# A change to a kernel

A Trainium2 kernel in Tile. Each change is traced through the code before it is run; then its result is given, and at the end why.

## The inputs

From the reference program:

~~~python
D_MODEL = 1024
BATCH = 1
SEQ = 2048
DEPTH = 2
HEAD_DIM = 64
ATTN_W = D_MODEL // 2
N_Q_HEADS = ATTN_W // HEAD_DIM
N_KV_HEADS = N_Q_HEADS // 4
GQA_GROUP = N_Q_HEADS // N_KV_HEADS
KV_W = N_KV_HEADS * HEAD_DIM
CONV_W = D_MODEL // 4
CONV_HEADS = CONV_W // HEAD_DIM
CONV_K = 3
FFT_W = D_MODEL // 4
FFT_GROUP_DIM = 64
FFT_GROUPS = FFT_W // FFT_GROUP_DIM
MIX_W = ATTN_W + CONV_W + FFT_W
IN_SIZES = (ATTN_W, KV_W, KV_W, ATTN_W, CONV_W, CONV_W, CONV_W, CONV_W, FFT_W, FFT_W)
IN_W = sum(IN_SIZES)
GRID_W = 64
ROPE_THETA = 10000.0
ROPE_HALF = HEAD_DIM // 2
Q_BLOCK = 128
RMS_EPS = 1e-6
LN_EPS = 1e-5
DEEPNORM_ALPHA = (2 * DEPTH) ** 0.25
DEEPNORM_BETA = (8 * DEPTH) ** -0.25
ADA_SCALE = 0.1
kernel_name = "hybrid_parallel_heads_deepnorm_encoder"
_drawn_inputs = setup_inputs
def setup_inputs(seed: int = 0) -> dict:
    key = jax.random.key(seed)
    ks = jax.random.split(key, 12)
    f32 = jnp.float32
    x = jax.random.normal(ks[0], (BATCH, SEQ, D_MODEL), f32)
    c = jax.random.normal(ks[1], (BATCH, D_MODEL), f32)
    w_ada = jax.random.normal(ks[2], (DEPTH, D_MODEL, 3 * D_MODEL), f32) * (D_MODEL ** -0.5) * ADA_SCALE
    b_ada = jax.random.normal(ks[3], (DEPTH, 3 * D_MODEL), f32) * 0.01
    w_in = jax.random.normal(ks[4], (DEPTH, D_MODEL, IN_W), f32) * (D_MODEL ** -0.5)
    q_gain = 1.0 + 0.05 * jax.random.normal(ks[5], (DEPTH, HEAD_DIM), f32)
    k_gain = 1.0 + 0.05 * jax.random.normal(ks[6], (DEPTH, HEAD_DIM), f32)
    conv_w = jax.random.normal(ks[7], (DEPTH, CONV_K, CONV_W), f32) * (CONV_K ** -0.5)
    f_mix = jax.random.normal(ks[8], (DEPTH, FFT_GROUPS, FFT_GROUP_DIM, FFT_GROUP_DIM), f32) * (FFT_GROUP_DIM ** -0.5)
    w_out = jax.random.normal(ks[9], (DEPTH, MIX_W, D_MODEL), f32) * (MIX_W ** -0.5) * DEEPNORM_BETA
    ln_g = 1.0 + 0.05 * jax.random.normal(ks[10], (DEPTH, D_MODEL), f32)
    ln_b = 0.01 * jax.random.normal(ks[11], (DEPTH, D_MODEL), f32)
    return {"x": x, "c": c, "w_ada": w_ada, "b_ada": b_ada, "w_in": w_in,
            "q_gain": q_gain, "k_gain": k_gain, "conv_w": conv_w, "f_mix": f_mix,
            "w_out": w_out, "ln_g": ln_g, "ln_b": ln_b}
def setup_inputs(seed=0):
    import zlib
    import numpy as np
    out = dict(_drawn_inputs(seed))
    spreads = {}
    factors = {'b_ada': 8.0, 'q_gain': 8.0, 'k_gain': 8.0, 'ln_b': 3.952}
    for name, (base, spread) in spreads.items():
        noise = np.random.default_rng([zlib.crc32(name.encode()), seed]).standard_normal(out[name].shape)
        drawn = base * np.exp(spread * noise) if base else spread * noise
        out[name] = __import__('jax').numpy.asarray(drawn.astype(out[name].dtype))
    for name, factor in factors.items():
        out[name] = (out[name] * factor).astype(out[name].dtype)
    return out
~~~

## The kernel

This version passes the check below. Parts that the changes do not touch are left out, as marked.

~~~python
import numpy as np
import concourse.bass as bass
import concourse.tile as tile
from concourse import mybir
from concourse.masks import make_identity
F32 = mybir.dt.float32
F32R = mybir.dt.float32r
AF = mybir.ActivationFunctionType
ALU = mybir.AluOpType
AX = mybir.AxisListType
P = 128
D = 1024
S = 2048
DEPTH = 2
NB = D // P
HD = 64
CH = 512
NCH = S // CH
NKT = S // P
NPAIR = 4
ALPHA = (2 * DEPTH) ** 0.25
LN_EPS = 1e-5
RMS_EPS = 1e-6
HALF_CH = NCH // 2
COL_Q0, COL_Q1, COL_KV = 0, 256, 512
COL_GA0, COL_GA1 = 768, 1024
COL_CU, COL_CB, COL_CC, COL_GC = 1280, 1536, 1792, 2048
COL_FU, COL_GF = 2304, 2560
class Trunk:
    def __init__(self, tc, ctx, args):
        self.tc = tc
        self.nc = tc.nc
        (self.x, self.c, self.w_ada, self.b_ada, self.w_in, self.q_gain, self.k_gain,
         self.conv_w, self.f_mix, self.w_out, self.ln_g, self.ln_b,
         self.k_cos, self.k_sin, self.k_dft, self.k_cdft, self.out) = args
        self.n = 0
        pool = lambda name, **kw: ctx.enter_context(tc.tile_pool(name=name, bufs=1, **kw))
        self.sb = pool("sb")
        self.ps = pool("ps", space=bass.MemoryType.PSUM)
        self.dr = pool("dr", space=bass.MemoryType.DRAM)
    BUFS = dict(H=32, KK=16, V=4, WR=5, WH=4, WL=4, TAB=8, XA=4, HS=2, EV=5, QS=4)
    PBUFS = dict(A=3, B=2, C=2, D=1)
    def t(self, tag, shape, dt=F32, bufs=None):
        self.n += 1
        return self.sb.tile(shape, dt, tag=tag, name=f"{tag}_{self.n}", bufs=bufs or self.BUFS[tag])
    def p(self, tag, shape=(P, CH)):
        self.n += 1
        return self.ps.tile(list(shape), F32, tag=tag, name=f"ps{tag}_{self.n}", bufs=self.PBUFS[tag])
    def const(self, name, shape, dt=F32):
        return self.sb.tile(shape, dt, tag=name, name=name, bufs=1)
    def dram(self, name, shape):
        return self.dr.tile(shape, F32, tag=name, name=name, bufs=1)
    def small(self, tag, shape, dt=F32, bufs=4):
        self.n += 1
        return self.sb.tile(shape, dt, tag=tag, name=f"{tag}_{self.n}", bufs=bufs)
    def setup(self):
        nc = self.nc
        self.ident = self.const("ident", [P, P])
        make_identity(nc, self.ident)
        self.mhalf = self.const("mhalf", [P, 8])
        nc.gpsimd.memset(self.mhalf, -0.5)
        self.ones = self.const("ones", [P, HD])
        nc.gpsimd.memset(self.ones, 1.0)
        self.alt = self.const("alt", [P, CH])
        nc.gpsimd.memset(self.alt[:, 0:CH:2], 1.0)
        nc.gpsimd.memset(self.alt[:, 1:CH:2], -1.0)
        self.cT = self.const("cT", [P, NB])
        nc.sync.dma_start(self.cT, self.c[0].rearrange("(b p) -> p b", p=P))
        self.crep = self.t("TAB", [P, NB, 32])
        nc.vector.tensor_copy(self.crep, self.cT.unsqueeze(2).to_broadcast([P, NB, 32]))
        self.qs = [[self.dram(f"qs{c}_{r}", [P, 4, P]) for r in range(NPAIR)] for c in range(NCH)]
        self.ga = [[self.dram(f"ga{b}_{c}", [P, CH]) for c in range(NCH)] for b in range(4)]
        self.gf = [[self.dram(f"gf{b}_{c}", [P, CH]) for c in range(NCH)] for b in range(2)]
        self.us = [[self.dram(f"us{b}_{c}", [P, CH]) for c in range(NCH)] for b in range(2)]
        self.yc = [[self.dram(f"yc{b}_{c}", [P, CH]) for c in range(NCH)] for b in range(2)]
        self.yf = [[self.dram(f"yf{b}_{c}", [P, CH]) for c in range(NCH)] for b in range(2)]
        self.gd = [self.dram(f"gd{l}", [D]) for l in range(DEPTH)]
        self.rs_dram = [self.dram(f"rs{i}", [2 * CH]) for i in range(2)]
        self.rc_dram = [self.dram(f"rc{i}", [2 * CH]) for i in range(2)]
        self.mods = {}
        self.bg = []
        self.later = []
        self.x1 = [self.dram(f"x1_{s}", [P, D]) for s in range(NKT)]
    def rsqrt(self, out, var, scale, eps, n):
        nc = self.nc
        nc.gpsimd.tensor_scalar(out, var, scale, eps, ALU.mult, ALU.add)
        nc.gpsimd.tensor_tensor(out, out, self.mhalf[:, 0:n], ALU.pow)
    def split(self, hi, lo, src, lo_eng=None, act=False):
        nc = self.nc
        if act:
            nc.scalar.activation(hi, src, AF.Copy)
        else:
            nc.vector.tensor_copy(hi, src)
        (lo_eng or nc.vector).tensor_tensor(lo, src, hi.bitcast(F32), ALU.subtract)
    def mod_start(self, l):
        nc = self.nc
        self.mods[l] = mod = self.small("mod", [P, 3 * NB], bufs=2)
        nc.sync.dma_start(mod, self.b_ada[l].rearrange("(b p) -> p b", p=P))
        nc.vector.tensor_scalar(mod[:, NB:], mod[:, NB:], 1.0, None, ALU.add)
    def mod_first(self, g):
        nc = self.nc
        ps = self.p("A", (P, P))
        for b in range(NB):
            w = self.t("H", [P, CH])
            nc.sync.dma_start(w, self.w_ada[0, b * P:(b + 1) * P, g * CH:(g + 1) * CH])
            for j in range(4):
                nc.tensor.matmul(ps[32 * j:32 * j + 32, :], self.crep[:, b, :], w[:, j * P:(j + 1) * P],
                                 start=(b == 0), stop=(b == NB - 1))
        self.mod_add(0, g, ps)
    def mod_add(self, l, g, ps):
        nc = self.nc
        rows = self.t("HS", [P, P])
        nc.scalar.activation(rows, ps, AF.Copy)
        pc = self.p("D", (P, P))
        nc.tensor.transpose(out=pc, in_=rows, identity=self.ident)
        m = self.mods[l][:, 4 * g:4 * g + 4]
        nc.vector.tensor_tensor(m, m, pc[:, 0:P:32], ALU.add)
    def mod_group(self, l, g, tag="WR"):
        nc = self.nc
        acc = self.t("HS", [P, CH])
        for b in range(NB):
            w = self.t(tag, [P, CH])
            nc.sync.dma_start(w, self.w_ada[l, b * P:(b + 1) * P, g * CH:(g + 1) * CH])
            if b == 0:
                nc.vector.tensor_scalar(acc, w, self.cT[:, 0:1], None, ALU.mult)
            else:
                nc.vector.scalar_tensor_tensor(acc, w, self.cT[:, b:b + 1], acc, ALU.mult, ALU.add)
        ps = self.p("D", (P, P))
        for j in range(4):
            nc.tensor.matmul(ps[32 * j:32 * j + 32, :], self.ones[:, 0:32], acc[:, j * P:(j + 1) * P], start=True, stop=True)
        self.mod_add(l, g, ps)
        if g == 5:
            nc.sync.dma_start(self.gd[l].rearrange("(b p) -> p b", p=P), self.mods[l][:, 2 * NB:])
    def row_stats(self, mv, halves):
        nc = self.nc
        st = self.small("bst", [P, 2, 6])
        for k in range(2):
            nc.vector.bn_stats(out=st[:, k, :], in_=halves[k])
        nc.vector.bn_aggr(out=mv, in_=st)
    X1_TAGS = ("WH", "WH", "WL", "WL")
    def h_norm(self, l, ch, tags=("XA",) * 4):
        nc = self.nc
        xs = []
        mv = self.small("hmv", [P, 4, 2], bufs=2)
        for s in range(4):
            si = ch * 4 + s
            src = self.x[0, si * P:(si + 1) * P, :] if l == 0 else self.x1[si]
            if tags == "KK":
                x2 = [self.t("KK", [P, CH]) for _ in range(2)]
                for k in range(2):
                    nc.sync.dma_start(x2[k], src[:, k * CH:(k + 1) * CH])
            else:
                xt = self.t(tags[s], [P, D])
                nc.sync.dma_start(xt, src)
                x2 = [xt[:, 0:CH], xt[:, CH:]]
            self.row_stats(mv[:, s, :], x2)
            xs.append(x2)
        rs = self.small("hrs", [P, 4], bufs=2)
        self.rsqrt(rs, mv[:, :, 1], 1.0, LN_EPS, 4)
        for s in range(4):
            for k in range(2):
                nc.vector.tensor_scalar(xs[s][k], xs[s][k], mv[:, s, 0:1], rs[:, s:s + 1], ALU.subtract, ALU.mult)
        return xs
    LO_POOL = ()
    H_ACT = (1, 3, 5, 7)
    W_ACT = (True, True)
    def h_trans(self, l, xs):
# ... lines 168 to 170 left out
        for b in range(NB):
            ps = self.p("C")
            for s in range(4):
                nc.tensor.transpose(out=ps[:, s * P:(s + 1) * P], in_=xs[s][b // 4][:, (b % 4) * P:(b % 4 + 1) * P], identity=self.ident)
            hf = self.t("HS", [P, CH])
            nc.scalar.activation(hf, ps, AF.Identity, bias=mod[:, b:b + 1], scale=mod[:, NB + b:NB + b + 1])
            hi = self.t("H", [P, CH], F32R)
            lo = self.t("H", [P, CH], F32R)
            self.split(hi, lo, hf, nc.gpsimd if b in self.LO_POOL else None, b in self.H_ACT)
            his.append(hi)
            los.append(lo)
        return his, los
    def load_w(self, l, col, nperm):
        nc = self.nc
        his, los = [], []
        for k in range(2):
            hi = self.t("WH", [P, 4, 256], F32R)
            lo = self.t("WL", [P, 4, 256], F32R)
            for j in range(2):
                raw = self.t("WR", [P, 2, 256])
                r0 = (k * 4 + j * 2) * P
                nc.sync.dma_start(raw, self.w_in[l, r0:r0 + 2 * P, col:col + 256].rearrange("(b p) n -> p b n", p=P))
                if nperm:
                    for bs in ([slice(0, 2)] if nperm == 256 else [slice(0, 1), slice(1, 2)]):
                        src = raw[:, bs, 0:nperm].rearrange("p b (h a j i) -> p (b h) j a i", a=2, j=2, i=16)
                        ds = slice(2 * j + bs.start, 2 * j + bs.stop)
                        dh = hi[:, ds, 0:nperm].rearrange("p b (h j a i) -> p (b h) j a i", a=2, j=2, i=16)
                        dl = lo[:, ds, 0:nperm].rearrange("p b (h j a i) -> p (b h) j a i", a=2, j=2, i=16)
                        for jj in range(2):
                            self.split(dh[:, :, jj], dl[:, :, jj], src[:, :, jj], self.W_LO(nc), self.W_ACT[0])
                if nperm < 256:
                    self.split(hi[:, 2 * j:2 * j + 2, nperm:], lo[:, 2 * j:2 * j + 2, nperm:], raw[:, :, nperm:], None, self.W_ACT[1])
            his.append(hi)
            los.append(lo)
        return his, los
    LATER = 2
    acc_tags = "AAABB"
    def acc_tag(self):
        self.acc_i = getattr(self, "acc_i", 0) + 1
        return self.acc_tags[self.acc_i % len(self.acc_tags)]
    def tok_group(self, l, col, nperm, hs, half, fn, w=None, late=None):
        nc = self.nc
        wh, wl = w or self.load_w(l, col, nperm)
        for sp in range(4 * HALF_CH // 2):
            if sp == 2 and late:
                late()
            ps = self.p(self.acc_tag(), (P, 2, 256))
            for s2 in range(2):
                s = sp * 2 + s2
                hh, hl = hs[s // 4]
                sl = slice((s % 4) * P, (s % 4 + 1) * P)
                for b in range(NB):
                    w1, w2 = wh[b // 4][:, b % 4, :], wl[b // 4][:, b % 4, :]
                    nc.tensor.matmul(ps[:, s2, :], hh[b][:, sl], w1, start=(b == 0), stop=False)
                    nc.tensor.matmul(ps[:, s2, :], hh[b][:, sl], w2, start=False, stop=False)
                    nc.tensor.matmul(ps[:, s2, :], hl[b][:, sl], w1, start=False, stop=(b == NB - 1))
            if len(self.later) >= self.LATER:
                self.later.pop(0)()
            fn(ps, half * 8 + sp * 2)
        if col != COL_KV:
            while self.later:
                self.later.pop(0)()
    def chan_group(self, l, col, hs, half, fn, by_chunk=False, also=None):
        nc = self.nc
        wh, wl = self.load_w(l, col, 0)
        for i in range(2 * HALF_CH):
# ... lines 237 to 240 left out
            for b in range(NB):
                w1, w2 = wh[b // 4][:, b % 4, cs], wl[b // 4][:, b % 4, cs]
                nc.tensor.matmul(ps, w1, hh[b], start=(b == 0), stop=False)
                nc.tensor.matmul(ps, w1, hl[b], start=False, stop=False)
                nc.tensor.matmul(ps, w2, hh[b], start=False, stop=(b == NB - 1))
            fn(ps, ct, half * HALF_CH + c2)
            if also:
                also()
    def rope_tables(self, l, half):
# ... lines 250 to 256 left out
        for name, gain in (("gq", self.q_gain), ("gk", self.k_gain)):
            g = self.small(name, [P, HD], bufs=1)
            nc.sync.dma_start(g, gain[l].partition_broadcast(P))
            gp = g.rearrange("p (a j i) -> p j a i", a=2, j=2)
            cg = self.t("TAB", [P, 8, HD])
            sg = self.t("TAB", [P, 8, HD])
            for j in range(2):
                bc = lambda jj: gp[:, jj].unsqueeze(1).to_broadcast([P, 8, 2, 16])
                nc.vector.tensor_tensor(v(cg, j), v(cos, j), bc(j), ALU.mult)
                nc.vector.tensor_tensor(v(sg, j), v(sin, j), bc(1 - j), ALU.mult)
            res.append((cg, sg))
        return res
    ROPE_ADD = staticmethod(lambda nc: nc.vector)
    ROPE_MUL = staticmethod(lambda nc: nc.vector)
    W_LO = staticmethod(lambda nc: nc.vector)
    def norm_rope(self, dst, ps, nh, tabs, s8):
        nc = self.nc
        cg, sg = tabs
        W = nh * HD
        sq = self.t("QS", [P, 2, W])
        nc.scalar.activation(sq, ps, AF.Square)
        r = self.small("rq", [P, 2 * nh])
        nc.vector.tensor_reduce(out=r, in_=sq.rearrange("p s (h d) -> p (s h) d", d=HD), axis=AX.X, op=ALU.add)
        self.rsqrt(r, r, 1.0 / HD, RMS_EPS, 2 * nh)
        v4 = lambda t: t.rearrange("p s (h d) -> p s h d", d=HD)
        tb = lambda t: t[:, s8:s8 + 2, :].unsqueeze(2).to_broadcast([P, 2, nh, HD])
        nc.vector.tensor_tensor(v4(dst), v4(ps), tb(cg), ALU.mult)
        t2 = sq
        for j in range(2):
            o = slice(j * 32, j * 32 + 32)
            i = slice((1 - j) * 32, (1 - j) * 32 + 32)
            nc.vector.tensor_tensor(v4(t2)[:, :, :, o], v4(ps)[:, :, :, i],
                                    sg[:, s8:s8 + 2, o].unsqueeze(2).to_broadcast([P, 2, nh, 32]), ALU.mult)
        self.ROPE_ADD(nc).tensor_tensor(dst, dst, t2, ALU.add)
        d3 = dst.rearrange("p s (h d) -> p (s h) d", d=HD)
        self.ROPE_MUL(nc).tensor_tensor(d3, d3, r.unsqueeze(2).to_broadcast([P, 2 * nh, HD]), ALU.mult)
    def do_q(self, l, grp, tabs):
        def fn(ps, s0):
            nc = self.nc
            qn = self.t("QS", [P, 2, 256])
            self.norm_rope(qn, ps, 4, tabs, s0 % 8)
            for r in range(2):
                nc.sync.dma_start(self.qs[s0 // 4][grp * 2 + r][:, s0 % 4:s0 % 4 + 2, :], qn[:, :, r * P:(r + 1) * P])
        return fn
    def do_kv(self, l, tabs):
        def fn(ps, s0):
            nc = self.nc
            ch, s = s0 // 4, s0 % 4
            if s == 0:
                self.V[ch] = self.t("V", [P, 4, P])
                for kv in range(2):
                    self.kk1[kv][ch] = self.t("KK", [P, CH], F32R)
                    self.kk2[kv][ch] = self.t("KK", [P, CH], F32R)
            nc.scalar.activation(self.V[ch][:, s:s + 2, :], ps[:, :, P:], AF.Copy)
            kn = self.t("QS", [P, 2, P])
            self.norm_rope(kn, ps[:, :, 0:P], 2, tabs, s0 % 8)
            kh = self.t("EV", [P, 2, 2, P], F32R)
            kl = self.t("TAB", [P, 2, 2, HD + 1], F32R)
            khf, klf = kh.bitcast(F32), kl.bitcast(F32)
            k4 = kn.rearrange("p s (h d) -> p s h d", d=HD)
            nc.vector.tensor_copy(kh[:, :, :, 0:HD], k4)
            nc.vector.tensor_copy(kh[:, :, :, HD:], k4)
            nc.vector.tensor_tensor(kl[:, :, :, 0:HD], k4, khf[:, :, :, 0:HD], ALU.subtract)
            nc.vector.tensor_copy(kl[:, :, :, HD:], self.ones[:, 0:4].rearrange("p (a b) -> p a b", a=2).unsqueeze(3))
            self.later.append(lambda: k_trans(ch, slice(s * P, s * P + 2 * P), khf, klf))
        def k_trans(ch, sl, khf, klf):
            nc = self.nc
            for src, dst, m in ((khf, self.kk1, P), (klf, self.kk2, HD + 1)):
                pt = self.p("D", (P, 2, 2, P))
                for kv in range(2):
                    for s2 in range(2):
                        nc.tensor.transpose(out=pt[0:m, kv, s2, :], in_=src[:, s2, kv, :], identity=self.ident)
                for kv in range(2):
                    nc.scalar.activation(dst[kv][ch][0:m, sl], pt[0:m, kv].rearrange("p a b -> p (a b)"), AF.Copy)
        return fn
    def spill(self, dst, func):
        def fn(ps, ct, ch):
            nc = self.nc
            e = self.t("EV", [P, CH])
            nc.scalar.activation(e, ps, func)
            nc.sync.dma_start(dst[ct][ch], e)
        return fn
    def conv_groups(self, l, hs, half):
        nc = self.nc
        if half == 0:
            self.cw = self.small("cw", [P, 2, 3], bufs=2)
            for ct in range(2):
                nc.sync.dma_start(self.cw[:, ct, :], self.conv_w[l, :, ct * P:(ct + 1) * P].rearrange("k p -> p k"))
            self.cedge = self.small("cedge", [P, 2, 3], bufs=2)
        cw, edge = self.cw, self.cedge
        w = lambda ct, k: cw[:, ct, k:k + 1]
        m, t = {}, {}
        def cu(ps, ct, ch):
            m[ct, ch] = self.t("EV", [P, CH])
            nc.scalar.activation(m[ct, ch], ps, AF.Copy)
        def cc(ps, ct, ch):
            mm = m[ct, ch]
            nc.vector.tensor_tensor(mm, ps, mm, ALU.mult)
            t[ct, ch] = tt = self.t("QS", [P, CH])
            nc.vector.tensor_scalar(tt, mm, w(ct, 1), None, ALU.mult)
            stt = nc.vector.scalar_tensor_tensor
            stt(tt[:, 1:], mm[:, 0:CH - 1], w(ct, 0), tt[:, 1:], ALU.mult, ALU.add)
            stt(tt[:, 0:CH - 1], mm[:, 1:], w(ct, 2), tt[:, 0:CH - 1], ALU.mult, ALU.add)
            if ch % HALF_CH:
                pm, pt = m[ct, ch - 1], t[ct, ch - 1]
                stt(tt[:, 0:1], pm[:, CH - 1:CH], w(ct, 0), tt[:, 0:1], ALU.mult, ALU.add)
                stt(pt[:, CH - 1:CH], mm[:, 0:1], w(ct, 2), pt[:, CH - 1:CH], ALU.mult, ALU.add)
            elif ch:
                stt(tt[:, 0:1], edge[:, ct, 0:1], w(ct, 0), tt[:, 0:1], ALU.mult, ALU.add)
                fix = self.small("cfix", [P, 1])
                stt(fix, mm[:, 0:1], w(ct, 2), edge[:, ct, 1:2], ALU.mult, ALU.add)
                nc.vector.tensor_tensor(fix, fix, edge[:, ct, 2:3], ALU.mult)
# ... lines 369 to 371 left out
        def gc(ps, ct, ch):
            s = self.t("EV", [P, CH])
            nc.scalar.activation(s, ps, AF.Silu)
            m[ct, ch] = s
        def cb(ps, ct, ch):
            s = m[ct, ch]
            nc.vector.tensor_tensor(s, ps, s, ALU.mult)
            tt = t[ct, ch]
            last = ch == HALF_CH - 1
            if last:
                nc.vector.tensor_copy(edge[:, ct, 1:2], tt[:, CH - 1:CH])
                nc.vector.tensor_copy(edge[:, ct, 2:3], s[:, CH - 1:CH])
            nc.vector.tensor_tensor(s, s, tt, ALU.mult)
            n = CH - 1 if last else CH
            nc.sync.dma_start(self.yc[ct][ch][:, 0:n], s[:, 0:n])
# ... lines 387 to 390 left out
    def in_proj(self, l, h0, xs, pre):
        self.V = [None] * NCH
        self.kk1 = [[None] * NCH for _ in range(2)]
        self.kk2 = [[None] * NCH for _ in range(2)]
        for half in range(2):
            hs = [h0]
# ... lines 397 to 399 left out
            (tq, tk), w = pre
            self.tok_group(l, COL_KV, P, hs, half, self.do_kv(l, tk), w, lambda: hs.append(self.h_trans(l, xs)))
            self.tok_group(l, COL_Q0, 256, hs, half, self.do_q(l, 0, tq))
            self.tok_group(l, COL_Q1, 256, hs, half, self.do_q(l, 1, tq))
            self.mod_bg(l, half)
            self.chan_group(l, COL_FU, hs, half, self.spill(self.us, AF.Copy))
            self.mod_bg(l, half)
            self.conv_groups(l, hs, half)
# ... lines 408 to 410 left out
            if half == 0:
                self.chan_group(l, COL_GA0, hs, half, self.spill(self.ga[0:2], AF.Silu))
                xs2 = self.h_norm(l, HALF_CH)
                xs3 = self.h_norm(l, HALF_CH + 1, "KK")
                self.chan_group(l, COL_GA1, hs, half, self.spill(self.ga[2:4], AF.Silu), by_chunk=True)
                h0 = self.h_trans(l, xs2)
            else:
# ... lines 418 to 426 left out
    def mod_bg(self, l, half):
        if self.modq:
            self.mod_group(*self.modq.pop(0))
# ... lines 430 to 447 left out
    def fourier(self, l):
# ... lines 449 to 452 left out
        for b in range(2):
# ... lines 454 to 469 left out
            A = []
            folds = []
            sp2 = self.small("sp2", [P, 2], bufs=2)
            for k, (a0, a1, op) in enumerate(((E0, E1, ALU.add), (O0, O1, ALU.subtract),
                                              (E0, E1, ALU.subtract), (O0, O1, ALU.add))):
                f = self.t("H", [P, CH])
                tt(f[:, 1:], a0[:, 1:], rev(a1), op)
# ... lines 477 to 480 left out
                elif k == 2:
                    tt(f[:, 0:1], u[0][:, 0:1], u[2][:, 0:1], ALU.subtract)
                else:
                    nc.vector.tensor_copy(f[:, 0:1], O1[:, 0:1])
                folds.append(f)
                yield
            nc.vector.tensor_copy(sp2[:, 0:1], E1[:, 0:1])
            tmp = self.t("HS", [P, CH])
            tt(tmp, folds[0], self.alt, ALU.mult)
            nc.vector.tensor_reduce(out=sp2[:, 1:2], in_=tmp, axis=AX.X, op=ALU.add)
            tt(sp2[:, 1:2], sp2[:, 1:2], E1[:, 0:1], ALU.add)
            yield
            for k, f in enumerate(folds):
                ps = self.p("C", (P, 4, P))
                for s in range(4):
                    nc.tensor.matmul(ps[:, s, :], f[:, s * P:(s + 1) * P], cm[k % 2][b], start=True, stop=True)
                af = self.t("HS", [P, 4, P])
                nc.scalar.activation(af, ps, AF.Copy)
                yield
                hi = self.t("H", [P, 4, P], F32R)
                lo = self.t("H", [P, 4, P], F32R)
                self.split(hi, lo, af)
                A.append((hi, lo))
            y = [self.t("H", [P, CH]) for _ in range(NCH)]
            for par in range(2):
                for q in range(2):
# ... lines 507 to 509 left out
                    for s in range(4):
# ... lines 511 to 514 left out
                        self.split(th, tl, raw)
                        tabs.append((th, tl))
                        yield
                    yield
                    if k == 0:
                        pp = self.p("D", (P, 2))
                        nc.tensor.matmul(pp, cm[0][b], sp2, start=True, stop=True)
                        so = self.small("so", [P, 2], bufs=2)
                        nc.vector.tensor_copy(so, pp)
                    acc = self.p("C")
                    for s in range(4):
                        th, tl = tabs[s]
                        nc.tensor.matmul(acc, ah[:, s, :], th, start=(s == 0), stop=False)
                        nc.tensor.matmul(acc, ah[:, s, :], tl, start=False, stop=False)
                        nc.tensor.matmul(acc, al[:, s, :], th, start=False, stop=(s == 3))
                    if q == 0:
                        yv = self.t("HS", [P, CH])
                        if par == 0:
                            nc.vector.scalar_tensor_tensor(yv, self.alt, so[:, 0:1], acc, ALU.mult, ALU.add)
                        else:
                            nc.scalar.activation(yv, acc, AF.Copy)
                        yield
                for i in range(2):
                    j0 = 256 * i
                    tt(y[i][:, par:CH:2], yv[:, j0:j0 + 256], acc[:, j0:j0 + 256], ALU.add)
                for ja, jb in self.mirror_runs(par, 1 - par, CH):
                    c, o = divmod(S - 2 * ja - par, CH)
                    end = o - 2 * (jb - ja)
                    tt(y[c][:, o:(end if end >= 0 else None):-2], yv[:, ja:jb], acc[:, ja:jb], ALU.subtract)
                if par == 0:
                    nc.vector.tensor_copy(y[2][:, 0:1], so[:, 1:2])
                yield
            for c in range(NCH):
                g = self.t("EV", [P, CH])
                nc.sync.dma_start(g, self.gf[b][c])
                tt(y[c], y[c], g, ALU.mult)
                nc.sync.dma_start(self.yf[b][c], y[c])
                yield
    @staticmethod
    def mirror_runs(par, ja, jb):
        runs = []
        j = ja
        while j < jb:
            c = (S - 2 * j - par) // CH
            k = j
            while k < jb and (S - 2 * k - par) // CH == c:
                k += 1
            runs.append((j, k))
            j = k
        return runs
    LEAD = 4
    def q_load(self, u):
        nc = self.nc
        qr = self.t("EV", [P, 4, P])
        nc.sync.dma_start(qr, self.qs[u["ch"]][u["pr"]])
        if u is self.units[0]:
            qts = [self.t("QS", [P, 4, 2 * HD + 1], F32R) for _ in range(2)]
        else:
            pair = self.t("WL", [P, 2, 4, 2 * HD + 1], F32R)
            qts = [pair[:, 0], pair[:, 1]]
        u["qt"] = qts
        u["qq1"], u["qq2"], u["mx"] = [], [], []
        for h in range(2):
            src = qr[:, :, h * HD:(h + 1) * HD]
            nc.vector.tensor_copy(qts[h][:, :, HD:2 * HD], src)
            nc.vector.tensor_tensor(qts[h][:, :, 0:HD], src, qts[h].bitcast(F32)[:, :, HD:2 * HD], ALU.subtract)
    def q_trans(self, u, h):
        nc = self.nc
        ps = self.p("D")
        for s in range(4):
            nc.tensor.transpose(out=ps[:, s * P:(s + 1) * P], in_=u["qt"][h].bitcast(F32)[:, s, 0:P], identity=self.ident)
        q1 = self.t("TAB", [P, CH], F32R)
        nc.scalar.activation(q1, ps, AF.Copy)
        u["qq1"].append(q1)
        u["mx"].append(self.small("mx", [P, 4, 4]))
    def row_max(self, u, i):
        nc = self.nc
        h, s, kc = i // 16, (i // 4) % 4, i % 4
        ps = self.p("B")
        nc.tensor.matmul(ps, u["qq1"][h][:, s * P:(s + 1) * P], self.kk1[u["kv"]][kc], start=True, stop=True)
        nc.vector.tensor_reduce(out=u["mx"][h][:, s, kc:kc + 1], in_=ps, axis=AX.X, op=ALU.max)
        if i % 16 == 15:
            nc.vector.tensor_reduce(out=u["qt"][h][:, :, 2 * HD], in_=u["mx"][h], axis=AX.X, op=ALU.max, negate=True)
    def guard_trans(self, u, h):
        nc = self.nc
        ps = self.p("D")
        for s in range(4):
            nc.tensor.transpose(out=ps[0:HD + 1, s * P:(s + 1) * P],
                                in_=u["qt"][h].bitcast(F32)[:, s, HD:2 * HD + 1], identity=self.ident)
        q2 = self.t("QS", [P, CH], F32R)
        nc.scalar.activation(q2[0:HD + 1, :], ps[0:HD + 1, :], AF.Copy)
        u["qq2"].append(q2)
    def max_events(self):
        n = len(self.units)
        ev = {}
        for ui in range(n):
            o = 32 * ui
            ev.setdefault(o - 12, []).append((self.q_load, (self.units[ui],)))
            for h in range(2):
                ev.setdefault(o - 7 + 2 * h, []).append((self.q_trans, (self.units[ui], h)))
                ev.setdefault(o + 20 + 16 * h, []).append((self.guard_trans, (self.units[ui], h)))
        for i in range(-12, 32 * n + 5):
            for f, a in ev.pop(i, ()):
                f(*a)
            if 0 <= i < 32 * n:
                self.row_max(self.units[i // 32], i % 32)
            yield i
    def max_until(self, i):
        for _ in range(3):
            if self.max_at < i:
                self.max_at = next(self.max_gen, 1 << 30)
    def first_unit(self, l):
        self.units = [dict(ch=ch, pr=pr, kv=pr // 2) for ch in range(NCH) for pr in range(NPAIR)]
        self.max_gen = self.max_events()
        self.max_at = -13
        while self.max_at < 36:
            for _ in range(2):
                self.max_at = next(self.max_gen)
            yield
    def background(self):
        while self.bg:
            try:
                next(self.bg[0])
                return
            except StopIteration:
                self.bg.pop(0)
    DVE_KT = (3, 7, 11, 15)
    def scores(self, u, kt, h):
        nc = self.nc
        kv = u["kv"]
        if h == 0:
            if kt == 0:
                u["P"], u["acc"], u["pend"] = {}, {"p": None, "d": None}, {"p": [], "d": []}
            u["P"][kt] = self.t("XA", [P, 2, CH])
        ks = slice((kt % 4) * P, (kt % 4 + 1) * P)
        ps = self.p("A")
        nc.tensor.matmul(ps, self.kk1[kv][kt // 4][:, ks], u["qq1"][h], start=True, stop=False)
        nc.tensor.matmul(ps, self.kk2[kv][kt // 4][0:HD + 1, ks], u["qq2"][h][0:HD + 1, :], start=False, stop=True)
        nc.scalar.activation(u["P"][kt][:, h, :], ps, AF.Exp, scale=HD ** -0.5)
    def weigh(self, u, kt):
        nc = self.nc
        kv = u["kv"]
        if kt == 0:
            u["pv"] = self.p("C")
        v = self.V[kt // 4][:, kt % 4, kv * HD:(kv + 1) * HD]
        pt = u["P"].pop(kt)
        for h in range(2):
            nc.tensor.matmul(u["pv"][h * HD:(h + 1) * HD, :], v, pt[:, h, :], start=(kt == 0), stop=(kt == NKT - 1))
        w = "d" if kt in self.DVE_KT else "p"
        eng = nc.vector if w == "d" else nc.gpsimd
        acc, pend = u["acc"], u["pend"]
        if acc[w] is None:
            pend[w].append(pt)
            if len(pend[w]) == 2:
                acc[w] = self.t("WH", [P, 2, CH])
                eng.tensor_tensor(acc[w], pend[w][0], pend[w][1], ALU.add)
        else:
            eng.tensor_tensor(acc[w], acc[w], pt, ALU.add)
    def finish(self, u, k):
        nc = self.nc
        if k == 1:
            u["y"] = self.t("EV", [P, CH])
            nc.scalar.activation(u["y"], u["pv"], AF.Copy)
        elif k == 2:
            u["ga"] = self.t("EV", [P, CH])
            nc.sync.dma_start(u["ga"], self.ga[u["pr"]][u["ch"]])
        elif k == 3:
            nc.gpsimd.tensor_tensor(u["y"], u["y"], u["ga"], ALU.mult)
        elif k == 4:
            nc.vector.tensor_tensor(u["acc"]["d"], u["acc"]["d"], u["acc"]["p"], ALU.add)
        elif k == 6:
            sm = self.p("D", (P, 256))
            for i in range(4):
                nc.tensor.matmul(sm[32 * i:32 * i + 32, :], self.ones[:, 0:32],
                                 u["acc"]["d"][:, i // 2, 256 * (i % 2):256 * (i % 2) + 256], start=True, stop=True)
            row = self.t("EV", [P, 256])
            nc.scalar.activation(row, sm, AF.Copy)
            d = self.rs_dram[(u["ch"] * NPAIR + u["pr"]) % 2]
            nc.sync.dma_start(d.rearrange("(i n) -> i n", i=4), row[0:P:32, :])
            u["rc"] = self.small("rc", [P, 8], bufs=2)
            nc.sync.dma_start(u["rc"], d.rearrange("(p n) -> p n", p=P))
        elif k == 8:
            nc.vector.reciprocal(out=u["rc"], in_=u["rc"])
            d = self.rc_dram[(u["ch"] * NPAIR + u["pr"]) % 2]
            nc.sync.dma_start(d.rearrange("(p n) -> p n", p=P), u["rc"])
            u["sm"] = self.t("HS", [P, CH])
            for h in range(2):
                nc.sync.dma_start(u["sm"][h * HD:(h + 1) * HD, :], d[h * CH:(h + 1) * CH].partition_broadcast(HD))
        elif k == 11:
            nc.vector.tensor_tensor(u["y"], u["y"], u["sm"], ALU.mult)
        elif k == 14:
            hi = self.t("H", [P, CH], F32R)
            nc.scalar.activation(hi, u["y"], AF.Copy)
            self.yat[u["pr"], u["ch"]] = [hi]
        elif k == 15:
            lo = self.t("H", [P, CH], F32R)
            hi = self.yat[u["pr"], u["ch"]][0]
            nc.vector.tensor_tensor(lo, u["y"], hi.bitcast(F32), ALU.subtract)
            self.yat[u["pr"], u["ch"]].append(lo)
    def attention(self, l):
        self.yat = {}
        n = len(self.units)
        for g0 in range(0, n * NKT + 16, 2):
            ui, kt = divmod(g0, NKT)
            steps = range(g0, g0 + 2)
            late = 2 * (g0 + NKT + self.LEAD)
            for i in range(4):
                if ui < n:
                    self.scores(self.units[ui], kt + i // 2, i % 2)
                if i:
                    self.max_until(late + i - 1)
            if ui < n and ui == n - 2 and kt == 0:
                self.wout_consts(l)
                self.bg.append(self.wout_early(l))
            if kt:
                for g in steps:
                    self.background()
            if 0 < g0 <= n * NKT:
                for g in steps:
                    self.weigh(self.units[(g - 2) // NKT], (g - 2) % NKT)
            self.max_until(late + 3)
            if ui:
                for g in steps:
                    self.finish(self.units[ui - 1], g % NKT)
            if not kt:
                for g in steps:
                    self.background()
    def wout_consts(self, l):
        nc = self.nc
        self.g1 = [self.t("TAB", [P, CH]) for _ in range(2)]
        for n in range(2):
            nc.sync.dma_start(self.g1[n], self.gd[l][n * CH:(n + 1) * CH].partition_broadcast(P))
        self.wo = {}
    def wout_block(self, l, b, n):
# ... lines 749 to 758 left out
        else:
            pair = self.t("WH" if b < 4 else "WL", [P, 2, CH], F32R)
            hi, lo = pair[:, 0], pair[:, 1]
        self.split(hi, lo, raw)
        self.wo[b, n] = (hi, lo)
    def wout_early(self, l):
        for b in range(4):
            self.wout_block(l, b, 0)
            yield
    def out_proj(self, l):
        nc = self.nc
        lnp = {}
        for nm, src in (("g", self.ln_g), ("b", self.ln_b)):
            for n in range(2):
                t = self.t("TAB", [P, CH])
                nc.sync.dma_start(t, src[l, n * CH:(n + 1) * CH].partition_broadcast(P))
                lnp[nm, n] = t
        for b in range(4, NB):
            self.wout_block(l, b, 0)
        nxt = xs1 = pre = None
        tail = []
        def finish(si, xt, mv, rs):
            nc.vector.tensor_scalar(xt, xt, mv[:, 0:1], rs, ALU.subtract, ALU.mult)
            for m in range(2):
                xm = xt[:, m * CH:(m + 1) * CH]
                nc.vector.tensor_tensor(xm, xm, lnp["g", m], ALU.mult)
                nc.gpsimd.tensor_tensor(xm, xm, lnp["b", m], ALU.add)
            nc.sync.dma_start(self.out[0, si * P:(si + 1) * P, :] if l == DEPTH - 1 else self.x1[si], xt)
        for ch in range(NCH):
# ... lines 788 to 805 left out
            def term(ps, s, b, n):
                sl = slice(s * P, (s + 1) * P)
                yh, yl = ys[b]
                wh, wl = self.wo[b, n]
                nc.tensor.matmul(ps, yh[:, sl], wh, start=(b == 0), stop=False)
                nc.tensor.matmul(ps, yh[:, sl], wl, start=False, stop=False)
                nc.tensor.matmul(ps, yl[:, sl], wh, start=False, stop=(b == NB - 1))
# ... lines 813 to 868 left out
def trunk_kernel(tc, *args):
    from contextlib import ExitStack
    with ExitStack() as ctx:
        Trunk(tc, ctx, args).run()
def shape_constants():
    f32 = np.float32
    rows = S // HD
    row = np.repeat(np.arange(rows, dtype=f32), HD)
    col = np.tile(np.arange(HD, dtype=f32), rows)
# ... lines 878 to 902 left out
_INS = ["x", "c", "w_ada", "b_ada", "w_in", "q_gain", "k_gain", "conv_w", "f_mix", "w_out", "ln_g", "ln_b"]
_CONSTS = ["k_cos", "k_sin", "k_dft", "k_cdft"]
_OUTS = [((1, S, D), "float32")]
def kernel(**inputs):
# ... lines 907 to 911 left out
    for name in _INS + _CONSTS:
        a = np.ascontiguousarray(consts[name] if name in consts else inputs[name])
        arrays[f"in_{name}"] = a
        args.append(nc.dram_tensor(f"in_{name}", a.shape, mybir.dt.from_np(a.dtype), kind="ExternalInput").ap())
    for i, (shape, dtype) in enumerate(_OUTS):
        args.append(nc.dram_tensor(f"out_{i}", shape, mybir.dt.from_np(np.dtype(dtype)), kind="ExternalOutput").ap())
# ... lines 918 to 922 left out
~~~

## The check

Each version is built for the chip and then run in the instruction-level simulator with its race detector on. The run must end, and the outputs must be finite and agree with the reference within bounds. A version can fail by a data race, a semaphore race, a deadlock, NaN or inf, wrong values, a read of memory that it has not written, or a refusal by the build. The simulator fills memory that was never written with NaN and refuses most reads of bytes that still belong to an earlier tile. Tile gives a tile its slot at its first write; tiles of one tag take their slots in the order in which the code first writes them, while other ready work may be reordered; a deadlock over slots is found when the kernel is built. The race detector takes semaphore waits and drains, with what follows from them, as order. Queue order serves between TensorE's matmuls and transposes, except in the row-tile case below; on another engine it does not order a compute instruction's write after an earlier compute instruction's read, whatever the distance. It also counts as data races, when nothing orders them, two engines on one PSUM bank and 32-partition quadrant, reads included; two matmuls from different row tiles of one tiling mode into one bank and quadrant; and two Pool instructions in which different Q7 cores both read or both write the same 16 partitions, the cores being counted from each operand's start partition. A wait on an engine's compute instruction covers its earlier compute instructions. Most reads of SBUF or PSUM bytes last written under another tensor's name are refused, padding included.

## Change 1, to the kernel above

~~~diff
--- before.py
+++ after.py
@@ -59,8 +59,11 @@
         make_identity(nc, self.ident)
         self.mhalf = self.const("mhalf", [P, 8])
         nc.gpsimd.memset(self.mhalf, -0.5)
-        self.ones = self.const("ones", [P, HD])
+        self.ones = self.const("ones", [P, 32])
         nc.gpsimd.memset(self.ones, 1.0)
+        self.first = self.const("first", [P, HD])
+        nc.gpsimd.memset(self.first, 0.0)
+        nc.gpsimd.memset(self.first[:, 0:1], 1.0)
         self.alt = self.const("alt", [P, CH])
         nc.gpsimd.memset(self.alt[:, 0:CH:2], 1.0)
         nc.gpsimd.memset(self.alt[:, 1:CH:2], -1.0)
@@ -127,7 +130,7 @@
                 nc.vector.scalar_tensor_tensor(acc, w, self.cT[:, b:b + 1], acc, ALU.mult, ALU.add)
         ps = self.p("D", (P, P))
         for j in range(4):
-            nc.tensor.matmul(ps[32 * j:32 * j + 32, :], self.ones[:, 0:32], acc[:, j * P:(j + 1) * P], start=True, stop=True)
+            nc.tensor.matmul(ps[32 * j:32 * j + 32, :], self.ones, acc[:, j * P:(j + 1) * P], start=True, stop=True)
         self.mod_add(l, g, ps)
         if g == 5:
             nc.sync.dma_start(self.gd[l].rearrange("(b p) -> p b", p=P), self.mods[l][:, 2 * NB:])
@@ -311,23 +314,23 @@
             kn = self.t("QS", [P, 2, P])
             self.norm_rope(kn, ps[:, :, 0:P], 2, tabs, s0 % 8)
             kh = self.t("EV", [P, 2, 2, P], F32R)
-            kl = self.t("TAB", [P, 2, 2, HD + 1], F32R)
+            kl = self.t("TAB", [P, 2, 2, 2 * HD], F32R)
             khf, klf = kh.bitcast(F32), kl.bitcast(F32)
             k4 = kn.rearrange("p s (h d) -> p s h d", d=HD)
             nc.vector.tensor_copy(kh[:, :, :, 0:HD], k4)
             nc.vector.tensor_copy(kh[:, :, :, HD:], k4)
-            nc.vector.tensor_tensor(kl[:, :, :, 0:HD], k4, khf[:, :, :, 0:HD], ALU.subtract)
-            nc.vector.tensor_copy(kl[:, :, :, HD:], self.ones[:, 0:4].rearrange("p (a b) -> p a b", a=2).unsqueeze(3))
+            nc.vector.tensor_tensor(kl[:, :, :, HD:], k4, khf[:, :, :, 0:HD], ALU.subtract)
+            nc.vector.tensor_copy(kl.rearrange("p a b d -> p (a b) d")[:, :, 0:HD], self.first.unsqueeze(1).to_broadcast([P, 4, HD]))
             self.later.append(lambda: k_trans(ch, slice(s * P, s * P + 2 * P), khf, klf))
         def k_trans(ch, sl, khf, klf):
             nc = self.nc
-            for src, dst, m in ((khf, self.kk1, P), (klf, self.kk2, HD + 1)):
+            for src, dst in ((khf, self.kk1), (klf, self.kk2)):
                 pt = self.p("D", (P, 2, 2, P))
                 for kv in range(2):
                     for s2 in range(2):
-                        nc.tensor.transpose(out=pt[0:m, kv, s2, :], in_=src[:, s2, kv, :], identity=self.ident)
+                        nc.tensor.transpose(out=pt[:, kv, s2, :], in_=src[:, s2, kv, :], identity=self.ident)
                 for kv in range(2):
-                    nc.scalar.activation(dst[kv][ch][0:m, sl], pt[0:m, kv].rearrange("p a b -> p (a b)"), AF.Copy)
+                    nc.scalar.activation(dst[kv][ch][:, sl], pt[:, kv].rearrange("p a b -> p (a b)"), AF.Copy)
         return fn
     def spill(self, dst, func):
         def fn(ps, ct, ch):
@@ -568,12 +571,13 @@
         qr = self.t("EV", [P, 4, P])
         nc.sync.dma_start(qr, self.qs[u["ch"]][u["pr"]])
         if u is self.units[0]:
-            qts = [self.t("QS", [P, 4, 2 * HD + 1], F32R) for _ in range(2)]
+            qts = [self.t("QS", [P, 4, P], F32R) for _ in range(2)]
         else:
-            pair = self.t("WL", [P, 2, 4, 2 * HD + 1], F32R)
+            pair = self.t("WL", [P, 2, 4, P], F32R)
             qts = [pair[:, 0], pair[:, 1]]
         u["qt"] = qts
         u["qq1"], u["qq2"], u["mx"] = [], [], []
+        u["nm"] = self.small("nm", [P, 2, 4], bufs=3)
         for h in range(2):
             src = qr[:, :, h * HD:(h + 1) * HD]
             nc.vector.tensor_copy(qts[h][:, :, HD:2 * HD], src)
@@ -582,10 +586,13 @@
         nc = self.nc
         ps = self.p("D")
         for s in range(4):
-            nc.tensor.transpose(out=ps[:, s * P:(s + 1) * P], in_=u["qt"][h].bitcast(F32)[:, s, 0:P], identity=self.ident)
+            nc.tensor.transpose(out=ps[:, s * P:(s + 1) * P], in_=u["qt"][h].bitcast(F32)[:, s, :], identity=self.ident)
         q1 = self.t("TAB", [P, CH], F32R)
         nc.scalar.activation(q1, ps, AF.Copy)
         u["qq1"].append(q1)
+        q2 = self.t("QS", [P, CH], F32R)
+        nc.sync.dma_start(q2, q1)
+        u["qq2"].append(q2)
         u["mx"].append(self.small("mx", [P, 4, 4]))
     def row_max(self, u, i):
         nc = self.nc
@@ -594,16 +601,14 @@
         nc.tensor.matmul(ps, u["qq1"][h][:, s * P:(s + 1) * P], self.kk1[u["kv"]][kc], start=True, stop=True)
         nc.vector.tensor_reduce(out=u["mx"][h][:, s, kc:kc + 1], in_=ps, axis=AX.X, op=ALU.max)
         if i % 16 == 15:
-            nc.vector.tensor_reduce(out=u["qt"][h][:, :, 2 * HD], in_=u["mx"][h], axis=AX.X, op=ALU.max, negate=True)
+            nc.vector.tensor_reduce(out=u["nm"][:, h, :], in_=u["mx"][h], axis=AX.X, op=ALU.max, negate=True)
     def guard_trans(self, u, h):
         nc = self.nc
-        ps = self.p("D")
-        for s in range(4):
-            nc.tensor.transpose(out=ps[0:HD + 1, s * P:(s + 1) * P],
-                                in_=u["qt"][h].bitcast(F32)[:, s, HD:2 * HD + 1], identity=self.ident)
-        q2 = self.t("QS", [P, CH], F32R)
-        nc.scalar.activation(q2[0:HD + 1, :], ps[0:HD + 1, :], AF.Copy)
-        u["qq2"].append(q2)
+        ps = self.p("D", (P, P))
+        nc.tensor.transpose(out=ps[0:4, :], in_=u["nm"][:, h, :], identity=self.ident)
+        rows = self.small("nmr", [4, P], F32R, bufs=2)
+        nc.scalar.activation(rows, ps[0:4, :], AF.Copy)
+        nc.sync.dma_start(u["qq2"][h][0:1, :].rearrange("o (s n) -> o s n", s=4), rows.unsqueeze(0))
     def max_events(self):
         n = len(self.units)
         ev = {}
@@ -649,7 +654,7 @@
         ks = slice((kt % 4) * P, (kt % 4 + 1) * P)
         ps = self.p("A")
         nc.tensor.matmul(ps, self.kk1[kv][kt // 4][:, ks], u["qq1"][h], start=True, stop=False)
-        nc.tensor.matmul(ps, self.kk2[kv][kt // 4][0:HD + 1, ks], u["qq2"][h][0:HD + 1, :], start=False, stop=True)
+        nc.tensor.matmul(ps, self.kk2[kv][kt // 4][:, ks], u["qq2"][h], start=False, stop=True)
         nc.scalar.activation(u["P"][kt][:, h, :], ps, AF.Exp, scale=HD ** -0.5)
     def weigh(self, u, kt):
         nc = self.nc
@@ -685,7 +690,7 @@
         elif k == 6:
             sm = self.p("D", (P, 256))
             for i in range(4):
-                nc.tensor.matmul(sm[32 * i:32 * i + 32, :], self.ones[:, 0:32],
+                nc.tensor.matmul(sm[32 * i:32 * i + 32, :], self.ones,
                                  u["acc"]["d"][:, i // 2, 256 * (i % 2):256 * (i % 2) + 256], start=True, stop=True)
             row = self.t("EV", [P, 256])
             nc.scalar.activation(row, sm, AF.Copy)
~~~

### Trace

1. Hunks in order.
- setup: `ones` narrows from [P,64] to [P,32]; new const `first` [P,64], zero with column 0 set to one, two Pool memsets.
- mod_group: the stationary operand becomes `self.ones` whole.
- do_kv: `kl` (tag TAB) grows to [P,2,2,128]; the low part moves to columns 64..127 and `first` goes to 0..63.
- k_trans: both transposes and copies cover 128 partitions.
- q_load: `qts` lose column 128 (tags QS, WL); new small `nm` [P,2,4], 3 bufs.
- q_trans: the transpose takes the whole row; `q2` (QS, F32R) is now allocated here and filled by a sync DMA from `q1`.
- row_max: the negated maximum goes to `nm`.
- guard_trans: one transpose of [P,4] into PSUM tag D, an ACT copy to `nmr` [4,P] F32R, then a sync DMA into row 0 of `q2`.
- scores: the second matmul contracts 128 rows. finish k=6: `self.ones` whole.

2. `ones`: every printed use wants 32 columns: mod_group, finish k=6. The old use `self.ones[:, 0:4]` in do_kv is removed. The stationary is [128,32] and the output 32 partitions, as before. Closes on those lines.

3. `first`: the second memset overwrites column 0 after the first, on Pool, on the same partitions. Tile tracks this write after write. The reader is the Vector copy in do_kv, under the same name. The shape of `kl.rearrange("p a b d -> p (a b) d")[:, :, 0:HD]` is [P,4,64], against the broadcast [P,4,64]. It closes.

4. Does `kl` fit TAB? 2*2*128*4 = 2048 bytes, equal to the `cg` tile [P,8,64]. Columns 64..127 come from `k4 - khf`, columns 0..63 from `first`, so all 512 elements are written before `k_trans` reads them. The transpose output `pt` [P,2,2,P] is 2048 bytes, one bank. All 128 rows of `kk2` are then written for `sl`; s=0 and s=2 cover columns 0..255 and 256..511.

5. Values. `q1` holds q-low in rows 0..63 and q-high in 64..127. `kk2` holds ones in row 0, zeros in rows 1..63 and k-low in 64..127. With row 0 of `q2` replaced by the negated maximum, the product is -max + 0*(q-low rows 1..63) + k-low*q-high. The old one was k-low*q-high + 1*(-max). The first matmul is unchanged, since it reads `q1`, whose row 0 is not touched. Values agree, provided the row DMA lands after the full copy.

6. Is the row written in the right layout? `nm[:, h, :]` is [P,4]; its transpose puts s on partitions 0..3. `rows.unsqueeze(0)` is [1,4,128], and the destination row 0 viewed as (s n) is [1,4,128]. Query s*128+n gets its own maximum. The source's partition dimension sits second after the unsqueeze; whether the builder accepts that view is not settled by a printed line.

7. Ordering: copy DMA, row DMA, scores read. All touch tile `q2`, so Tile's access history places waits between them; queue order is not needed. The Trainium skill states that two DMAs through one queue are not ordered, so a completion wait has to come, and Tile generates it.

8. QS slots, 4. Unit 0: qt0, qt1, then `q2` at events -7 and -5. Unit 1: `q2` at 25 and 27, taking the slots of qt0 and qt1, whose last reader is now q_trans. Unit 2: event 57, reached at g0=8 (late=56), while unit 0's scores run to g0=14. Does that deadlock? The write waits for unit 0's last score. Those scores need A, XA, `kk1`, `kk2`, `q1` and their own `q2`, none of them from a later QS tile. The D bank of q_trans is emptied into `q1` without `q2`. Unit 2's guard is at event 84, g0=22, after the slots have come back. A middle unit u repeats this with a shift of 16u; the last units request nothing more. No cycle shows. Lines of fourier and wout_block are left out and might use QS; that is not guessed.

9. `nm` has 3 bufs: unit u's last read is event 32u+36, unit u+3's first write 32u+111. `nmr` has 2 bufs: the third guard waits for the first row DMA, which is independent of it. Both close.

10. Space: growth is +256 (`first`) -128 (`ones`) +96 (`nm`) +1024 (`nmr`), less 4*32 for WL and 64 or more for QS: about 1 KiB. The printed large tags sum to 204800 bytes and the printed small ones to about 6000, of about 212992. fourier_mix_mats and out_proj hold unseen tiles, so the total cannot be formed.

11. Are the new DMAs legal for their queue? `q1 = self.t("TAB", [P, CH], F32R)`, `q2 = self.t("QS", [P, CH], F32R)`, `nc.sync.dma_start(q2, q1)`. Source and destination carry the same declared dtype, which looks like a plain copy. The Trainium skill's page on DMA bandwidth and descriptors, however, says that a float32r source is read as float32, so a transfer into a float32r destination always counts as a cast, that casting is for the GpSimd queue only, and that this is enforced at build time. `nc.sync` is a hardware-generated queue. Neither operand is bitcast here, unlike `u["qt"][h].bitcast(F32)` a few lines above.

12. Does a printed line of the passing code already do such a transfer? The sync loads go to F32 tiles such as `raw`, `w`, `qr`, `xt`, `mod`, `g`, `u["ga"]`, which are F32 by the default of `t` and `small`; F32R tiles such as `hi`, `lo`, `kk1` and the old `q2` are written by ACT or Vector. So no earlier transfer speaks against the rule. The row DMA has the same fault: `rows` is F32R through `self.small("nmr", [4, P], F32R, bufs=2)` and `u["qq2"][h]` is F32R.

13. Weighing. Arithmetic, order and slots close as far as printed. The cast rule is met while the instruction is created, at the first q_trans of unit 0, before any simulation and on every schedule. A space overflow is only possible, and would be a refusal too. The forecast is that the build refuses the float32r copy on the sync queue.

Verdict before the run: the build refuses it (chance of passing: 8 in 100).

### Result

The version was refused by the build.

~~~text
ValueError: only gpsimd can initiate dmas that cast (dtypes that differ, or float32r to float32r), but attempted to cast in_=AP(tensor=Tile(name='TAB_775_5086', shape=VecI64([128, 512]), dtype=dt.float32r, base_partition=0, manual_sbuf_range=None, manual_base_name=None, donated_from=None), offset=0, ap=[[512, 128], [1, 512]], const_val=None, runtime_checks=(), dep_tracking_offset=None) to out=AP(tensor=Tile(name='QS_776_5088', shape=VecI64([128, 512]), dtype=dt.float32r, base_partition=0, manual_sbuf_range=None, manual_base_name=None, donated_from=None), offset=0, ap=[[512, 128], [1, 512]], const_val=None, runtime_checks=(), dep_tracking_offset=None)
  line 424, in <lambda>: also = lambda: [next(pre, None) for _ in range(3)]
  line 637, in first_unit: self.max_at = next(self.max_gen)
  line 623, in max_events: f(*a)
  line 594, in q_trans: nc.sync.dma_start(q2, q1)
~~~

## Trying a fix

Step 11 found it: `TAB_775_5086` is `q1`, `QS_776_5088` is `q2`, both float32r, refused at line 594. Step 12 names the row copy's same slip. Both need the GpSimd queue, which keeps float32r writes; step 6's second-dimension partition step can be avoided with four leading-dimension slices.

~~~diff
--- before.py
+++ after.py
@@ -592,5 +592,5 @@
         u["qq1"].append(q1)
         q2 = self.t("QS", [P, CH], F32R)
-        nc.sync.dma_start(q2, q1)
+        nc.gpsimd.dma_start(q2, q1)
         u["qq2"].append(q2)
         u["mx"].append(self.small("mx", [P, 4, 4]))
@@ -609,5 +609,6 @@
         rows = self.small("nmr", [4, P], F32R, bufs=2)
         nc.scalar.activation(rows, ps[0:4, :], AF.Copy)
-        nc.sync.dma_start(u["qq2"][h][0:1, :].rearrange("o (s n) -> o s n", s=4), rows.unsqueeze(0))
+        for s in range(4):
+            nc.gpsimd.dma_start(u["qq2"][h][0:1, s * P:(s + 1) * P], rows[s:s + 1, :])
     def max_events(self):
         n = len(self.units)
~~~

GpSimd may cast, and ACT has already rounded both sources, so the copies keep their values. Each row slice now has its partition in the leading dimension, [1,128] on both sides, and Tile orders it after the full copy. New risks are the Pool queue waiting on a QS slot while Pool sums free XA slots, and the SBUF total, which left-out tiles hide. These weigh less than the mended refusal. Chance of passing: 70 in 100.

The patched version was refused by the build.

~~~text
ValueError: Not enough space for pool "sb" with 208.65625 kb per partition, max_allocated=0 in MemoryType.SB. There was 207.8740234375 kb per partition left
  Pool allocated at kernel.py:37
  line 925, in kernel: trunk_kernel(tc, *args)
  line 877, in trunk_kernel: with ExitStack() as ctx:
~~~

### A second try, on top of the first

The refusal at line 594 is gone; a space overflow that it hid now shows. Pool "sb" asks for 208.65625 kb per partition and 207.8740234375 kb are left: 213664 against 212863 bytes, 801 too many. Step 10 counted about 1 KiB of growth, and the largest part is `nmr`: 128 four-byte values in 2 bufs, 1024 bytes. That line set the overflow off. One buffer of it would return only 512, and dropping `first` as well only 768. A repair has to return at least 801 bytes. `nmr` exists only to bring four partitions onto one. Transposing one column of `nm` at a time puts every row on partition 0, so ACT can write row 0 of `q2` straight from PSUM, without `nmr` or its DMAs. Sharing another tag would add slot waits.

~~~diff
--- before.py
+++ after.py
@@ -605,10 +605,8 @@
     def guard_trans(self, u, h):
         nc = self.nc
-        ps = self.p("D", (P, P))
-        nc.tensor.transpose(out=ps[0:4, :], in_=u["nm"][:, h, :], identity=self.ident)
-        rows = self.small("nmr", [4, P], F32R, bufs=2)
-        nc.scalar.activation(rows, ps[0:4, :], AF.Copy)
+        ps = self.p("D")
         for s in range(4):
-            nc.gpsimd.dma_start(u["qq2"][h][0:1, s * P:(s + 1) * P], rows[s:s + 1, :])
+            nc.tensor.transpose(out=ps[0:1, s * P:(s + 1) * P], in_=u["nm"][:, h, s:s + 1], identity=self.ident)
+        nc.scalar.activation(u["qq2"][h][0:1, :], ps[0:1, :], AF.Copy)
     def max_events(self):
         n = len(self.units)
~~~

The pool shrinks by 1024 bytes and needs 801, so 223 remain. Each transpose writes [1,128] at partition 0, four fill one bank, and ACT rounds the row as before. Tile orders that write after the copy from `q1` and before the scores. Left open are the Pool-queue copy's wait for a QS slot, with bank D held until the row is written, and the simulator's handling of a float32r copy. No cycle shows in the printed order. Chance of passing: 79 in 100.

The patched version passed the check.

The run confirms the patched version in the simulator, not on a chip: the GpSimd copy, the slots and the space pass together, and neither try is proven alone. The patch cures both faults. It gives up the single transpose and the row DMA; ACT writes the row again. "Both need the GpSimd queue" is too strong: float32 views of both operands would make a plain copy, which the sync queue may start.

## Why change 1 failed

The deciding rule is in the first message: only gpsimd may start a DMA that casts, and float32r to float32r counts as one. The Trainium skill's DMA page says the same. Before the change `q2` was written by ACT, so no float32r DMA was printed.

Space is the second fault. A tile takes its free-dimension bytes on every partition, however few it uses, so `nmr` with four rows costs as much as one with 128. The narrower slots that the change brought did not pay for it.

On a chip. The build refuses this version, so no program exists and nothing reaches a chip.

The trace in hindsight. The forecast was right. Step 11 decided it, by setting the two F32R declarations against the cast rule; step 12 confirmed that the printed sync loads go to F32 tiles.

Step 10 named the second fault as possible, and the first try's run met it. Its terms hold: 256 - 128 + 96 + 1024 - 4*32 - 64 is 1056 bytes, the most that the growth can be, since step 10 counts 64 or more for QS. Without `nmr` at most 32 remain, which fit.

Step 6's doubt whether the builder accepts `rows.unsqueeze(0)` stays open: the first build stopped earlier, and the first try removed that view. What step 6 missed is the addressing: a DMA takes an SBUF operand's partitions from the leading dimension alone and applies later steps inside that partition's row. Its "Query s*128+n gets its own maximum" therefore does not follow for that view, even if the builder accepts it. The pass bears out step 8's finding of no cycle for the patched version, whose copy is on the GpSimd queue; the version with both DMAs on the sync queue was never scheduled.

To carry over. When a change adds a DMA, check the dtype of both operands: a float32r destination on any queue but GpSimd's is refused as a cast even from a float32r source, unless both sides are viewed as F32. Then count each new tile's bytes per partition times its bufs, however few partitions it has.
